# A change to a kernel

A Trainium2 kernel in raw Bass. Each change is traced through the code before it is run; then its result is given, and at the end why.

## The inputs

From the reference program:

~~~python
D_MODEL = 1024
BATCH = 1
SEQ = 256
DEPTH = 2
HEAD_DIM = 64
A_Q_HEADS = 8
A_KV_HEADS = 2
A_BLOCK = 128
WINDOW = 128
ROPE_THETA = 10000.0
B_HEADS = 8
GRID_W = 64
NA_MAX_KH = 8
NA_KW = 16
NA_QBLOCK_W = 16
NA_SPAN_W = 2 * NA_KW
A_Q_DIM = A_Q_HEADS * HEAD_DIM
A_KV_DIM = A_KV_HEADS * HEAD_DIM
B_DIM = B_HEADS * HEAD_DIM
ATTN_IN = A_Q_DIM + 2 * A_KV_DIM + 3 * B_DIM
ATTN_OUT = A_Q_DIM + B_DIM
SSM_D_INNER = 2 * D_MODEL
SSM_HEAD_DIM = 64
SSM_HEADS = SSM_D_INNER // SSM_HEAD_DIM
SSM_GROUPS = 8
SSM_STATE = 128
SSM_CONV = 5
SSM_CHUNK = 128
SSM_CONV_DIM = SSM_D_INNER + 2 * SSM_GROUPS * SSM_STATE
SSM_IN = SSM_D_INNER + SSM_CONV_DIM + 2 * SSM_HEADS
D_FF = 4 * D_MODEL
DN_ALPHA = (2 * DEPTH) ** 0.25
DN_BETA = (8 * DEPTH) ** -0.25
LN_EPS = 1e-5
RMS_EPS = 1e-5
NEG_INF = -1e30
N_ATTN_LAYERS = (DEPTH + 1) // 2
N_SSM_LAYERS = DEPTH // 2
MIX_WIDTH = D_MODEL
CONV_CH = MIX_WIDTH // 2
CONV_GROUPS = 8
CONV_K = 31
DIFF_WIDTH = MIX_WIDTH - CONV_CH
D_FF_2 = 2816
def setup_inputs(seed=0):
    out = dict(first_inputs(seed))
    for name, value in second_inputs(seed + 1).items():
        if name != "x":
            out[name + "_2"] = value
    return out
def setup_inputs(seed=0):
    import zlib
    import numpy as np
    out = dict(_drawn_inputs(seed))
    spreads = {}
    factors = {'attn_sink': 8.0,
     'attn_rpb': 8.0,
     'ssm_conv_b': 4.026,
     'ssm_D': 4.839,
     'ffn1_norm_2': 4.919,
     'mix_norm_2': 2.914,
     'conv_norm_2': 20.475,
     'q_norm_2': 6.886,
     'k_norm_2': 7.37,
     'lambda_q2_2': 6.746,
     'lambda_k2_2': 3.6,
     'subln_norm_2': 18.095,
     'ffn2_norm_2': 6.152,
     'conv_b_2': 5.845,
     'lambda_q1_2': 5.435}
    for name, (base, spread) in spreads.items():
        noise = np.random.default_rng([zlib.crc32(name.encode()), seed]).standard_normal(out[name].shape)
        drawn = base * np.exp(spread * noise) if base else spread * noise
        out[name] = __import__('jax').numpy.asarray(drawn.astype(out[name].dtype))
    for name, factor in factors.items():
        out[name] = (out[name] * factor).astype(out[name].dtype)
    return out
~~~

## The kernel

This version passes the check below. Parts that the changes do not touch are left out, as marked.

~~~python
from contextlib import ExitStack
import math
import numpy as np
import concourse.bass as bass
from concourse import mybir
F32 = mybir.dt.float32
F32R = mybir.dt.float32r
ACT = mybir.ActivationFunctionType
ALU = mybir.AluOpType
AX = mybir.AxisListType
P = 128
T = 256
# ... lines 13 to 26 left out
DI = 2 * D
# ... lines 28 to 75 left out
LN_NAMES = ["ln1_0", "ln2_0", "ln1_1", "ffn1_0"]
LN_COUNT = {n: i + 1 for i, n in enumerate(LN_NAMES)}
# ... lines 78 to 86 left out
for _n, _w in (("ident", P), ("rot", P), ("dup0", P), ("rdup0", P), ("dup1", P), ("rdup1", P),
# ... lines 88 to 93 left out
def shape_constants():
# ... lines 95 to 100 left out
    put("ident", eye)
# ... lines 102 to 154 left out
def two_blocks(nc, A, out):
    with ExitStack() as ctx:
        def sb(name, shape, dt=F32):
            return ctx.enter_context(nc.sbuf_tensor(name, shape, dt))
        def sem(name):
            return ctx.enter_context(nc.semaphore(name))
# ... lines 161 to 174 left out
        ident = sb("ident", [P, P])
# ... lines 176 to 191 left out
        pg = ctx.enter_context(nc.psum_tensor("pg", [P, 4, 512], F32))
        class Carve:
            def __init__(self, at=0):
                self.at = at
            def __call__(self, *shape):
# ... lines 197 to 202 left out
                elif len(shape) == 3:
# ... lines 204 to 240 left out
        xs = cv(TT, DI)
# ... lines 242 to 310 left out
        def turn_out(name, b):
            if name in by_columns:
                return (pg[:, 2, :], pg[:, 3, :], acc[:, 0, :], acc[:, 2, :])[b]
            return pg[:, b % 4, :]
# ... lines 315 to 375 left out
        turned = sem("turned")
        gained = sem("gained")
# ... lines 378 to 389 left out
        rope_done = sem("rope_done")
        score_done = sem("score_done")
        score_taken = sem("score_taken")
        max_ready = sem("max_ready")
        exp_done = sem("exp_done")
        p_ready = sem("p_ready")
        pT_done = sem("pT_done")
        pt_ready = sem("pt_ready")
        pv_done = sem("pv_done")
        ot_hi = sem("ot_hi")
        ot_ready = sem("ot_ready")
        act_done = sem("act_done")
        h32_ready = sem("h32_ready")
        h_hi = sem("h_hi")
        h_sum = sem("h_sum")
        gate_lo = sem("gate_lo")
        gate_sum = sem("gate_sum")
        gate_taken = sem("gate_taken")
        rstd_ready = sem("rstd_ready")
        rstd_spread = sem("rstd_spread")
        rb_ready = sem("rb_ready")
        up_lo = sem("up_lo")
        h_ready = sem("h_ready")
        stored = sem("stored")
        dt_sum = sem("dt_sum")
        dt_soft = sem("dt_soft")
        dt_ready = sem("dt_ready")
        dt_ln = sem("dt_ln")
        g_ready = sem("g_ready")
        sums_ready = sem("sums_ready")
        decay_turned = sem("decay_turned")
        decay_ready = sem("decay_ready")
        sel_ready = sem("sel_ready")
        conv_done = sem("conv_done")
        conv_silu = sem("conv_silu")
        first_tile = sem("first_tile")
        xsT_done = sem("xsT_done")
        xs_ready = sem("xs_ready")
        z_ready = sem("z_ready")
        cb_done = sem("cb_done")
        skip_ready = sem("skip_ready")
        diff_done = sem("diff_done")
        e_ready = sem("e_ready")
        e_sum = sem("e_sum")
        m_ready = sem("m_ready")
        head_done = sem("head_done")
        y_gated = sem("y_gated")
        y_added = sem("y_added")
        y_stat = sem("y_stat")
        y_moved = sem("y_moved")
# ... lines 440 to 445 stand in the diff
        rel_sum = sem("rel_sum")
        rel_row = sem("rel_row")
        rel_out = sem("rel_out")
        gate_raw = sem("gate_raw")
        mix_rstd = sem("mix_rstd")
        mix_spread = sem("mix_spread")
        mix_rb = sem("mix_rb")
        gate_ready = sem("gate_ready")
        u_ready = sem("u_ready")
        qk_sq = sem("qk_sq")
        qk_sum = sem("qk_sum")
        qk_std = sem("qk_std")
        qk_rstd = sem("qk_rstd")
        qk_exp = sem("qk_exp")
        qk_spread = sem("qk_spread")
        qk_ready = sem("qk_ready")
        v_ready = sem("v_ready")
        sc2_done = sem("sc2_done")
        sc2_taken = sem("sc2_taken")
        mx2_ready = sem("mx2_ready")
        ex2_done = sem("ex2_done")
        mix_ready = sem("mix_ready")
        mixT_done = sem("mixT_done")
        mixT_ready = sem("mixT_ready")
        o2_done = sem("o2_done")
        osq_std = sem("osq_std")
        o2_norm = sem("o2_norm")
        oT_done = sem("oT_done")
        o2_hi = sem("o2_hi")
        o2_ready = sem("o2_ready")
        cconv = sem("cconv")
        diag_ready = sem("diag_ready")
        pe_conv = sem("pe_conv")
        csq = sem("csq")
        csum = sem("csum")
        cstd = sem("cstd")
        crstd = sem("crstd")
        cspread = sem("cspread")
        cnorm = sem("cnorm")
        c_hi = sem("c_hi")
        c_ready = sem("c_ready")
        def at(base, it, per):
            return base if it is None else base + it * per
        def head_pair(n):
            c = 2 * ((n - 4) // 2)
            return K2[:, c:c + 2, :].rearrange("p c t -> p (c t)")
        def padded_queries(n, m):
            c = 2 * ((n - 4) // 2)
            return Q2[m * HD:(m + 1) * HD, m, c:c + 2, :].rearrange("p c t -> p (c t)")
        class Link:
# ... lines 496 to 522 left out
        def _(sp):
# ... lines 524 to 568 left out
            for n, c in enumerate(SSM_COLS):
                if n == DT_AT:
                    load(U_SSM + n, v_ssm[:, :, c:c + 64], width=KC * 64)
                elif n > DT_AT:
# ... lines 573 to 592 left out
        def _(pool):
# ... lines 594 to 667 left out
            for g in range(SG):
                b = g % 2
                pool.wait_ge(xs_ready, g + 1)
                for h in range(g * GH, (g + 1) * GH):
                    pool.wait_ge(e_ready, 2 * h + 2)
                    e = E[:, h % 4, 0:4:3, :]
                    pool.tensor_tensor(e, e, E[:, h % 4, 4:6, :], ALU.add).then_inc(e_sum, 1)
                    t = h % GH
                    if t < TT:
                        if g >= 2 and t == 0:
                            pool.wait_ge(y_gated, g - 1)
                        xg = xs[:, t, g * U:g * U + U].rearrange("p (h e) -> p h e", h=GH)
                        ds = d_skip[:, g * GH:(g + 1) * GH]
                        pool.tensor_tensor(xD[b][:, t, :].rearrange("p (h e) -> p h e", h=GH), xg,
                                           ds.unsqueeze(2).broadcast_to([P, GH, HD]), ALU.mult).then_inc(skip_ready, 1)
            pool.wait_ge(norm_ready, NORM_AT["ln1_1"] + 2)
            pool.dma_start(rel[0:BUCKETS, :], A["rel_bias_2"]).then_inc(lam_in, 16)
            for i, n in enumerate(("lambda_q1_2", "lambda_q2_2")):
                pool.dma_start(lam_q[:, 2 * i:2 * i + 2, :], A[n].unsqueeze(0).broadcast_to([P, DEPTH, HD])) \
                    .then_inc(lam_in, 16)
            for i, n in enumerate(("lambda_k1_2", "lambda_k2_2")):
                pool.dma_start(lam_k[:, 2 * i:2 * i + 2, :], A[n].unsqueeze(0).broadcast_to([P, DEPTH, HD])) \
                    .then_inc(lam_in, 16)
            pool.wait_ge(h_ready, HG_MLP[1] + 3)
            settle(2, "ln1_1")
            rows_load(3)
            pool.wait_ge(rel_row, 1)
            pool.dma_start(rel_dram, rvec[0:DH, :]).then_inc(rel_out, 16)
            pool.wait_ge(rel_out, 16)
            for h in range(DH):
                for off, k0, n in ((128, 0, 128), (0, 128, 256)):
                    src = bass.AP(rel_dram.tensor, rel_dram.offset + h * 384 + off, [[1, P], [1, n]])
                    pool.dma_start(rbias[:, h, k0:k0 + n], src).then_inc(bias_in, 16)
            for h in range(DH):
                pool.wait_ge(bias_evac, h + 1)
                if h == 0:
                    pool.wait_ge(const_in, CONST_BLK)
                pool.tensor_tensor(rbias[:, h, :], rbias[:, h, :], blk_const("causal"), ALU.add) \
                    .then_inc(bias_ready, 1)
            for l in range(DEPTH):
                if l == 0:
                    split(U_FFN[0] + 1)
                for u in range(U_MIX[l] + 2, U_MIX_OUT[l] + OUT_UNITS):
                    split(u)
        @block.scalar
        def _(act):
            link = Link(act, act_link)
            def split(u, it=None, per=0):
                if u >= N_UNITS:
                    return
                act.wait_ge(raw_ready[u % RING], at(16 * (u // RING + 1), it, 16 * per // RING))
                if u >= RING:
                    act.wait_ge(unit_done, at(u - RING + 1, it, per))
                act.copy(w_hi[:, u % RING, :], w_raw[:, u % RING, :]).then_inc(hi_ready, 1)
            def turn(name, gain, bias):
                turn_banks(name, gain, bias, 0, TURN_CHUNKS[TURNS.index(name)] // 2)
# ... lines 724 to 740 stand in the diff
                for t in range(TT):
                    act.wait_ge(var_ready, 2 * (k - 1) + t + 1)
                    act.activation(std[:, t:t + 1], mv[:, t, 1:2], ACT.Sqrt, bias=lnb[:, 0:1]) \
                        .then_inc(std_ready, 1)
                    if t == 0:
                        link(act.activation(part[:, 0:1], mv[:, 0, 0:1], ACT.Identity, scale=-1.0))
                        act.wait_ge(norm_ready, NORM_AT[LN_NAMES[k - 1]] + 1)
                        link(act.activation(part[:, 1:2], part[:, 0:1], ACT.Identity, scale=rstd[:, 0:1]))
                        for a in range(2):
                            cols = slice(a * 512, a * 512 + 512)
                            act.activation(xn[:, 0, cols], X[:, 0, cols], ACT.Identity, scale=rstd[:, 0:1],
                                           bias=part[:, 1:2]).then_inc(norm_first, 1)
            def turn_columns(name, gain, base):
                def square(q):
                    t, a = quarters(True)[q]
                    act.wait_ge(x_new, base + q + 1)
                    link(act.activation(scrap[q], X[:, t, a * 512:(a + 1) * 512].rearrange("p (a n) -> p a n", a=2),
                                        ACT.Square, accum_out=ssum[:, q:q + 1]))
                    if a == 0:
                        link(act.activation(part[:, t:t + 1], ssum[:, q:q + 1], ACT.Identity, scale=1.0 / D,
                                            bias=lnb[:, 1:2]))
                    else:
                        act.activation(std[:, t:t + 1], ssum[:, q:q + 1], ACT.Sqrt, bias=part[:, t:t + 1],
                                       scale=1.0 / D).then_inc(std_ready, 1)
                square(0)
                turn_banks(name, gain, None, 0, 2)
                square(1)
                square(2)
                turn_banks(name, gain, None, 2, 4)
                square(3)
            def rms_tile(t, src_ready, base):
                for a in range(2):
                    q = 2 * t + a
                    act.wait_ge(src_ready, base + q + 1)
                    link(act.activation(scrap[q], X[:, t, a * 512:(a + 1) * 512].rearrange("p (a n) -> p a n", a=2),
                                        ACT.Square, accum_out=ssum[:, q:q + 1]))
                    if a == 0:
                        link(act.activation(part[:, t:t + 1], ssum[:, q:q + 1], ACT.Identity, scale=1.0 / D,
                                            bias=lnb[:, 1:2]))
                act.activation(std[:, t:t + 1], ssum[:, q:q + 1], ACT.Sqrt, bias=part[:, t:t + 1],
                               scale=1.0 / D).then_inc(std_ready, 1)
            def hidden(h, u_in, it=None, per_h=0, per_u=0, b=0):
                act.wait_ge(unit_done, at(u_in + 1, it, per_u))
                act.copy(act_pair, low_half(b)).then_inc(act_done, 1)
            def gate_low(u_in, it=None, per_u=0, b=0):
                act.wait_ge(unit_done, at(u_in + 1, it, per_u))
                act.copy(act_pair, low_half(b)).then_inc(gate_lo, 1)
            def gate_silu(h, it=None, per_h=0):
                act.wait_ge(gate_sum, at(h - HG_FFN[0] + 1, it, per_h))
                act.activation(act_buf[:, :], act_buf[:, :], ACT.Silu).then_inc(act_done, 1)
# ... lines 791 to 873 left out
            act.dma_start(ident[:, :], A["consts"][:, 0:P]).then_inc(ident_in, 16)
# ... lines 875 to 907 left out
            for n in range(A_UNITS):
# ... lines 909 to 918 left out
                elif n == 1:
                    act.copy(q_raw[:, 1, 0:T], bank[:, 0:T])
                    act.copy(q_raw[:, 1, T:2 * T], acc[:, 2, 0:T]).then_inc(attn_evac, 1)
                elif n == 2:
                    act.copy(k_raw, bank[:, 0:T])
                    act.copy(va, bank[:, T:2 * T].rearrange("p (t n) -> p t n", t=TT)).then_inc(attn_evac, 1)
                elif n < 5:
                    act.copy(QT[:, 4 + 2 * (n - 3):6 + 2 * (n - 3), :].rearrange("p c (r x) -> p c r x", x=GRID_W),
                             mirrored(bank, 2)).then_inc(attn_evac, 1)
                elif n < 7:
                    act.copy(KT[:, 2 + 2 * (n - 5):4 + 2 * (n - 5), :], pair).then_inc(attn_evac, 1)
                elif n == 8:
# ... lines 931 to 972 left out
            act.copy(ident_r[:, :], ident[:, :]).then_inc(sel_ready, 1)
# ... lines 974 to 1029 left out
            def squares(g):
                act.wait_ge(y_gated, g + 1)
                for t in range(TT):
                    ins = act.activation(scrap[3].rearrange("p a n -> p (a n)")[:, t * U:(t + 1) * U],
                                         xs[:, t, g * U:g * U + U], ACT.Square, accum_out=ysq[:, t, g:g + 1])
# ... lines 1035 to 1058 left out
            for l in range(DEPTH):
# ... lines 1060 to 1069 left out
                def diag_taps(j):
                    for k in range(DIAGS[j], DIAGS[j + 1]):
                        wc = COL["conv_w"] + l * P + 4 * k + 3
                        ins = act.activation(diag_tap(k), ident[:, :], ACT.Identity, scale=pcol[:, wc:wc + 1])
# ... lines 1074 to 1152 left out
                for t in range(TT):
                    ins = act.activation(cdev[:, t:t + 1], square_sum(t), ACT.Sqrt, bias=lnb[:, 1:2], scale=1.0 / CCH)
                ins.then_inc(cstd, 1)
                link(act.activation(part[:, 0:1], lnb[:, 0:1], ACT.Silu))
                for i, (a, z) in enumerate(((0, 1), (1, 2), (2, 4))):
                    act.wait_ge(cnorm, 3 * l + i + 1)
                    for c in range(a, z):
                        k = COL["conv_norm"] + 4 * l + c
                        ins = act.activation(c32[:, c, :], osq[c // 2][:, c % 2, :], ACT.Silu, scale=pcol[:, k:k + 1])
                    link(ins)
                    act.copy(op_hi[:, 8 + a:8 + z, :], c32[:, a:z, :]).then_inc(c_hi, 1)
                    if i == 0:
                        act.wait_ge(unit_done, u + 10)
                        act.activation(V2[:, 1, :], acc[:, 1, :], ACT.Identity, scale=rstd[:, 1:2]) \
                            .then_inc(v_ready, 1)
                exp_step(4)
                exp_step(5)
                split(o + 2)
                exp_step(6)
                exp_step(7)
                link(act.activation(part[:, 0:1], lnb[:, 0:1], ACT.Sqrt))
                turned_mix(2)
                o2_square(l, 0)
                o2_root(l, 0)
                turned_mix(3)
                o2_high(l, 0)
                split(o + 3)
                o2_square(l, 1)
                o2_root(l, 1)
                o2_high(l, 1)
                for n in range(2, OUT_UNITS):
                    split(U_MIX_OUT[l] + n + 2)
                turn_columns(f"ffn2_{l}", COL["ffn2"] + 8 * l, 4 * (5 + 3 * l))
                swiglu(U_FFN[2 * l + 1], HG_FFN[2 * l + 1])
        @block.vector
        def _(dve):
            link = Link(dve, dve_link)
            def split(u, it=None, per=0):
                if u >= N_UNITS or it is None and by_pool(u):
                    return
                dve.wait_ge(hi_ready, at(u + 1, it, per))
                if it is None and by_pool(u - 1):
                    dve.wait_ge(lo_ready, u)
                s = u % RING
                dve.tensor_tensor(w_lo[:, s, :], w_raw[:, s, :], w_hi[:, s, :].bitcast(F32), ALU.subtract) \
                    .then_inc(lo_ready, 1)
            def turn(name, gain=None, u_next=None):
                turn_banks(name, gain, 0, TURN_CHUNKS[TURNS.index(name)] // 2)
                if u_next is not None:
                    split(u_next)
# ... lines 1203 to 1209 stand in the diff
                    if name in LN_COUNT and b == 0:
                        for c in range(2):
                            if c == 0:
                                dve.wait_ge(half_gained, LN_COUNT[name])
                            else:
                                dve.wait_ge(gained, k + 1)
                            link(dve.tensor_copy(op_hi[:, c, :], turn_buf[:, 0, c, :]))
                            ins = dve.tensor_tensor(op_lo[:, c, :], turn_buf[:, 0, c, :], op_hi[:, c, :].bitcast(F32),
                                                    ALU.subtract)
                            if c == 0:
                                ins.then_inc(half_ready, 1)
                    elif name in LN_COUNT:
                        link(dve.tensor_copy(hi, turn_buf[:, b % 2, :, :]))
                        ins = dve.tensor_tensor(op_lo[:, dst, :], turn_buf[:, b % 2, :, :], hi.bitcast(F32),
# ... lines 1224 to 1231 stand in the diff
                            if c == 0:
                                ins.then_inc(y_half, 1)
                    elif gain is None:
                        ins = dve.tensor_tensor(op_lo[:, dst, :], turn_out(name, b).rearrange("p (c t) -> p c t", c=2),
                                                hi.bitcast(F32), ALU.subtract)
                    else:
                        for c in range(2):
                            j = 2 * b + c
                            ins = dve.scalar_tensor_tensor(out=op_lo[:, j, :],
                                                           in0=turn_out(name, b)[:, c * T:(c + 1) * T],
                                                           scalar=pcol[:, gain + j:gain + j + 1],
                                                           in1=op_hi[:, j, :].bitcast(F32),
                                                           op0=ALU.mult, op1=ALU.subtract)
                    ins.then_inc(xt_ready, 1)
            def bank_done(u_last, k, q):
                if q < 3:
                    dve.wait_ge(sum_done, 3 * (k - 1) + q + 1)
                else:
                    dve.wait_ge(unit_done, u_last + 1)
            def rstd_make(k, t):
                dve.wait_ge(std_ready, 2 * (k - 1) + t + 1)
                link(dve.reciprocal(rstd[:, t:t + 1], std[:, t:t + 1]))
            def ln(u_last, k, apply):
                if k > 1:
                    dve.wait_ge(x_settled, 2 * (k - 1))
                for q in range(4):
                    t, a = q // 2, q % 2
                    bank_done(u_last, k, q)
                    x = X[:, t, a * 512:(a + 1) * 512]
                    dve.scalar_tensor_tensor(out=x, in0=x, scalar=ALPHA, in1=acc[:, q, :], op0=ALU.mult,
                                             op1=ALU.add).then_inc(x_new, 1)
                    if q == 2:
                        dve.wait_ge(std_ready, 2 * (k - 1) + 1)
                        dve.reciprocal(rstd[:, 0:1], std[:, 0:1]).then_inc(norm_ready, 1)
                    dve.wait_ge(x_new, 4 * (k - 1) + q + 1)
                    ins = dve.bn_stats(stats[:, t, a, :], x)
                    if a == 1:
                        link(ins)
                        dve.bn_aggr(mv[:, t, :], stats[:, t, :, :].rearrange("p a n -> p (a n)")) \
                            .then_inc(var_ready, 1)
                apply(k, 1)
            def normalise(k, t):
                rstd_make(k, t)
                parts = KC // 2
                w = D // parts
                for i in range(parts):
                    dve.tensor_scalar(xn[:, t, i * w:(i + 1) * w], X[:, t, i * w:(i + 1) * w], mv[:, t, 0:1],
                                      rstd[:, t:t + 1], ALU.subtract, ALU.mult).then_inc(norm_ready, 1)
            def settle(k, t):
                if t == 0:
# ... lines 1282 to 1384 left out
            def xs_evac(dve, j):
                dve.wait_ge(xsT_done, j + 1)
                dve.tensor_copy(xs[:, :, j * U:j * U + U], acc[:, 2 + j % 2, :].rearrange("p (t n) -> p t n", t=TT)) \
# ... lines 1388 to 1563 left out
            def y_add(g):
                dve.wait_ge(head_done, GH * (g + 1))
                dve.wait_ge(skip_ready, TT * (g + 1))
                dve.tensor_tensor(xs[:, :, g * U:g * U + U], acc[:, g % 2, :].rearrange("p (t n) -> p t n", t=TT),
                                  xD[g % 2], ALU.add).then_inc(y_added, 1)
            def y_gate(g):
                dve.wait_ge(y_added, g + 1)
                dve.wait_ge(z_ready, Z_UNITS // 2)
                yg = xs[:, :, g * U:g * U + U]
                dve.tensor_tensor(yg, yg, silz[:, :, g * U:g * U + U], ALU.mult).then_inc(y_gated, 1)
            def y_stats(g, t):
                dve.wait_ge(y_gated, g + 1)
                dve.bn_stats(ystat[:, t, g, :], xs[:, t, g * U:g * U + U]).then_inc(y_stat, 1)
# ... lines 1577 to 1606 left out
            def group_norm(g0, g1):
                for g in range(g0, g1):
                    for t in range(TT):
                        ins = dve.tensor_scalar(xs[:, t, g * U:g * U + U], xs[:, t, g * U:g * U + U],
# ... lines 1611 to 1830 left out
        def _(pe):
# ... lines 1832 to 1861 left out
            def project_fresh(u, fresh):
                take(u)
                for k0, k1 in LN_STEPS:
                    for c in range(2):
                        for k in range(k0, k1):
                            if c == 0 and k == 0:
                                pe.wait_ge(gained, TURN_BANK[fresh] + 1)
                                pe.wait_ge(half_ready, LN_COUNT[fresh])
                            elif c == 0 and (k == 1 or k % 2 == 0):
# ... lines 1871 to 1893 left out
            def project_pair(u, b, it=None, per=0, fresh=None, between=None, halves=False):
                take(u, it, per)
                if fresh in LN_COUNT:
# ... lines 1897 to 1899 left out
                for c, k0, k1 in order:
# ... lines 1901 to 1903 left out
                    for k in range(k0, k1):
                        if fresh in LN_COUNT and c == 0 and k == 0:
                            pe.wait_ge(gained, TURN_BANK[fresh] + 1)
                            pe.wait_ge(half_ready, LN_COUNT[fresh])
                        elif fresh and c == 0 and (k % 2 == 0 or fresh in LN_COUNT and k == 1):
# ... lines 1909 to 1929 left out
                        for t in range(TT):
                            for h in range(2):
                                ins = add(k, t, h)
                else:
                    for q, (t, h) in enumerate(quarters(columns is not None)):
                        for k in range(2):
                            if q == 2 and k == 1 and columns is not None:
                                turn_half(columns, 0)
                            ins = add(k, t, h)
                        if q < 3:
                            ins.then_inc(sum_done, 1)
                ins.then_inc(unit_done, 1)
            def output_part(u, chunk, i, first, last):
                k, t, h = i // 4, i // 2 % 2, i % 2
                ts = slice(t * P, t * P + P)
                o = k * D + h * 512
                return three(acc[:, 2 * t + h, :], wslice(u, o, o + 512),
                             (op_hi[:, chunk + k, ts], op_lo[:, chunk + k, ts]), first and k == 0, last and k == 1,
                             swap=True)
            def turn_chunk(src, j, t):
                o = pg[:, j // 2 % 4, (j % 2) * T + t * P:(j % 2) * T + t * P + P]
                return pe.transpose(o, src[:, t, j * P:(j + 1) * P], ident[:, :])
            def sums_before(name):
                l = int(name[-1])
                return 4 * (3 * l + {"ffn1": 3, "mix": 4, "ffn2": 5}[name[:-2]])
            def turn_half(name, a):
                for b in (2 * a, 2 * a + 1):
                    for t in range(TT):
                        pe.wait_ge(x_new, sums_before(name) + 2 * a + t + 1)
                        for j in (2 * b, 2 * b + 1):
                            o = (j % 2) * T + t * P
                            ins = pe.transpose(turn_out(name, b)[:, o:o + P], X[:, t, j * P:(j + 1) * P], ident[:, :])
                    ins.then_inc(turned, 1)
            def turn(name, src):
                n = TURNS.index(name)
                ready = NORM_AT[name]
                for t in range(TT):
                    for j in range(KC):
                        if name in LN_COUNT and t == 0 and j % 4 == 0:
                            pe.wait_ge(norm_first, 2 * LN_COUNT[name] - 1 + j // 4)
                        if NORM_PARTS[n] > 2 and t == 1 and j % 2 == 0:
                            pe.wait_ge(norm_ready, ready + 2 + j // 2)
                        ins = turn_chunk(src, j, t)
                        if t == 1 and j % 2 == 1:
                            ins.then_inc(turned, 1)
                    if name in LN_COUNT and t == 0:
                        warm(acc[:, 0, :], 3)
            def turn_group(g):
                pe.wait_ge(norm_ready, NORM_AT["y"] + g + 1)
                if g >= 4:
# ... lines 1980 to 1986 stand in the diff
                if between:
                    between()
                def groups(u1, h1, it=None, first=False, last=False):
                    for j in range(3):
                        if j or last:
                            pe.wait_ge(h32_ready, at(h1 + j, it, 3))
                        project_pair(u1 + 2 * j, 2 if j == 0 and not last else 0, it, 6)
                        pe.wait_ge(h_ready, at(h1 + j, it, 3))
                        if first and between and j == 0:
                            pe.wait_ge(rel_row, 1)
                        output(u1 + 1 + 2 * j, 8, first and j == 0, False, it, 6)
                groups(u0 + 1, h0 + 1, first=True)
                with pe.Fori(0, (G1 - 1) // 3 - 2) as it:
                    groups(u0 + 7, h0 + 4, it)
                if late:
                    late(0)
                groups(u0 + 2 * G1 - 7, h0 + G1 - 3, last=True)
                if late:
                    late(2)
                pe.wait_ge(h_ready, h0 + G1)
                output(u0 + 2 * G1 - 1, 10, False, True)
            def swiglu(u0, h0, fresh, columns=None):
                project_pair(u0, FRESH if fresh in LN_COUNT else 0, fresh=fresh, halves=True,
                             between=(lambda: turn_half(fresh, 1)) if fresh in by_columns else None)
                def spread_rstd():
                    pe.wait_ge(rstd_ready, (h0 - HG_FFN[0]) // G2 + 1)
                    for t in range(TT):
                        ins = pe.matmul(acc[:, 1, t * P:(t + 1) * P], rstd[:, t:t + 1].broadcast_to([P, P]),
                                        ident[:, :], start=True, stop=True)
                    ins.then_inc(rstd_spread, 1)
                late = fresh in LN_COUNT
                project_pair(u0 + 1, 2, between=None if late else spread_rstd)
                def group(u, h, it=None, first=False):
                    if not (first and late):
                        pe.wait_ge(gate_taken, at(h - HG_FFN[0], it, 1))
                    project_pair(u, 0, it, 3, between=spread_rstd if first and late else None)
                    pe.wait_ge(h_sum, at(h, it, 1))
                    project_pair(u + 1, 2, it, 3)
                    pe.wait_ge(h_ready, at(h, it, 1))
                    output(u + 2, 8, first, False, it, 3)
                group(u0 + 2, h0 + 1, first=True)
                with pe.Fori(0, G2 - 3) as it:
                    group(u0 + 5, h0 + 2, it)
                group(u0 + 3 * G2 - 4, h0 + G2 - 1)
                pe.wait_ge(h_ready, h0 + G2)
                output(u0 + 3 * G2 - 1, 10, False, True, columns=columns)
            def warm(bank, n):
                for _ in range(n):
                    pe.matmul(bank, zeros[:, 0:1].broadcast_to([P, P]), zeros[:, 0:1].broadcast_to([P, 512]),
                              start=True, stop=True)
# ... lines 2037 to 2047 left out
            def key_spread(j):
# ... lines 2049 to 2051 left out
                for c in range(2):
                    for t in range(TT):
                        k = (c * TT + t) * 2
                        ins = pe.matmul(spread_bank(j)[:, c * T + t * P:c * T + t * P + P],
                                        hexp[:, j % 2, k * HD:(k + 2) * HD], ident[:, :], start=True, stop=True)
# ... lines 2057 to 2070 left out
            def turn_x(a):
                for t in range(TT):
                    pe.wait_ge(x_in[2 * a + t], 16)
                    for j in range(4 * a, 4 * a + 4):
                        ins = turn_chunk(X, j, t)
                        if t == 1 and j % 2 == 1:
                            ins.then_inc(turned, 1)
# ... lines 2078 to 2099 left out
            def prob_turn(h):
# ... lines 2101 to 2104 left out
                for kt in range(TT):
                    for qt in range(TT):
                        ins = pe.transpose(pg[:, 0, kt * T + qt * P:kt * T + qt * P + P],
                                           prob[:, h % 4, qt, kt * P:kt * P + P], ident[:, :])
                ins.then_inc(pT_done, 1)
            def prob_turn_pair(h):
# ... lines 2111 to 2113 left out
                for g in (h, h + 1):
                    for kt in range(TT):
                        for qt in range(TT):
                            for r in range(2):
                                last = g > h and kt == TT - 1 and qt == TT - 1
                                rows, o = slice(r * HD, r * HD + HD), (g % 2) * T + (kt * TT + qt) * HD
                                ins = pe.transpose(acc[:, 1 + r, o:o + HD],
                                                   prob[rows, g % 4, qt, kt * P:kt * P + P], ident[rows, rows])
# ... lines 2122 to 2137 left out
            def par_turn(b0, b1):
                for b in range(b0, b1):
                    r = ROW_BLOCKS[b]
                    pe.transpose(par_block(b)[:, 0:r], prow[0:r, b, :], ident[0:r, 0:r]).then_inc(par_turned, 1)
            for n in range(A_UNITS):
# ... lines 2143 to 2156 left out
                elif n >= 7:
                    project_wide(u, n - 7, (1, 0), first_tile if n == 8 else None, attn_evac if n == 7 else None, 7,
                                 beside)
                elif n < 2:
# ... lines 2161 to 2261 left out
            for n in range(len(SSM_COLS)):
                u = U_SSM + n
                bank = pg[:, n % 4, :]
                if n >= 4:
                    if n < CONV_UNITS:
                        pe.wait_ge(conv_done, n - 3)
                    elif n > DT_AT:
# ... lines 2269 to 2276 left out
                elif n > DT_AT:
                    project_wide(u, z % 2, (z // 2 % 2 * 2, z // 2 % 2 * 2 + 1))
                elif n == 0:
# ... lines 2280 to 2282 left out
                if n == DT_AT + 7:
                    pe.wait_ge(sums_ready, 1)
                    for t in range(TT):
                        ins = pe.transpose(acc[:, 1, t * 64:t * 64 + 64], dt_a[:, t * P:t * P + P], ident[0:64, 0:64])
                    ins.then_inc(decay_turned, 1)
                if XS_AT <= n < XS_AT + Z_UNITS:
# ... lines 2289 to 2292 left out
                    for t in range(TT):
                        for c in range(2):
                            ins = pe.transpose(acc[:, 2 + j % 2, t * U + c * P:t * U + c * P + P],
                                               xsT[:, j % 2, c, t * P:t * P + P], ident[:, :])
# ... lines 2297 to 2308 left out
                    if h >= 2:
                        pe.wait_ge(e_ready, 2 * (h - 2) + d + 1)
                    g = g_pair[:, :, :, :].rearrange("p t a n -> p (t a n)")[:, (1 - d) * P:(4 - d) * P]
                    pe.matmul(o, select[:, r:r + 1].broadcast_to([P, P]), g, start=True, stop=False)
                    o = o.rearrange("p (a n) -> p a n", n=P)[:, 0:3:2, :]
                    pe.matmul(o, ident_r[:, :], neg_tri[:, d:d + 1, :].broadcast_to([P, 2, P]), start=False,
                              stop=True).then_inc(diff_done, 1)
            def y(h):
                g = h // GH
                e0 = (h % GH) * HD
                pe.wait_ge(m_ready, h + 1)
                if h % GH == 0 and g >= 2:
                    pe.wait_ge(y_gated, g - 1)
                for lt, terms in enumerate((((0, 0), (2, 1)), ((1, 0), (3, 1)))):
                    for i_, (a, st) in enumerate(terms):
                        ins = pe.matmul(acc[:, g % 2, lt * U + e0:lt * U + e0 + HD], E[:, h % 4, a, :],
                                        xs[:, st, h * HD:(h + 1) * HD], start=i_ == 0, stop=i_ == 1)
                ins.then_inc(head_done, 1)
            pe.wait_ge(z_ready, Z_UNITS // 2 - 1)
            pe.wait_ge(xs_ready, 8)
            pe.wait_ge(g_ready, 1)
            pe.wait_ge(sel_ready, 1)
            cb(0)
            diff(0)
            pe.wait_ge(z_ready, Z_UNITS // 2)
            diff(1)
            for h in range(SH):
                if h == 0:
                    warm(acc[:, 3, :], 5)
                if h + 2 < SH:
                    if (h + 2) % GH == 0:
                        cb((h + 2) // GH)
                    diff(h + 2)
                if h == 0:
                    warm(acc[:, 3, :], 5)
                if h == SH - 1:
                    warm(pg[:, 0, :], 4)
                y(h)
            turn_group(0)
            pe.wait_ge(y_added, SG - 1)
            warm(acc[:, 0, :], 3)
            for n in range(DI // U - 1):
                u = U_SSM_OUT + n
                take(u)
                if n == 0:
                    pe.wait_ge(y_half, 1)
                else:
                    pe.wait_ge(xt_ready, TURN_BANK["y"] + n + 1)
                for i in range(8):
                    if n == 0 and i == 1:
# ... lines 2359 to 2365 stand in the diff
                    ins = output_part(u, 2 * n, i, n == 0, False)
                ins.then_inc(unit_done, 1)
            pe.wait_ge(xt_ready, TURN_BANK["y"] + SG)
            output(U_SSM_OUT + SG - 1, 2 * (SG - 1), False, True)
            warm(pg[:, 3, :], 4)
            turn("ln1_1", xn)
            def distance_bias():
                pe.wait_ge(lam_in, 80)
                pe.wait_ge(const_in, CONST_BLK)
                pe.matmul(acc[0:DH, 0, 0:384], rel[0:BUCKETS, :], blk_const("buckets")[0:BUCKETS, :], start=True,
                          stop=True).then_inc(rel_sum, 1)
            def bias_strips(h0):
                pe.wait_ge(bias_in, 16 * (2 + DH * 2))
                if h0:
                    pe.wait_ge(bias_evac, h0)
                for h in (h0, h0 + 1):
                    pe.matmul(pg[:, 2 + h % 2, 0:384], blk_const("flip"), rbias[:, h, :], start=True, stop=True) \
                        .then_inc(bias_flipped, 1)
            mlp(U_MLP[1], HG_MLP[1], "ln1_1", distance_bias, bias_strips)
            for l in range(DEPTH):
                if l == 0:
                    pe.wait_ge(bias_evac, DH)
                    warm(pg[:, 3, :], 4)
                    turn("ffn1_0", xn)
                swiglu(U_FFN[2 * l], HG_FFN[2 * l], f"ffn1_{l}", f"mix_{l}")
                def score2(s):
                    h, m = s // 2, s % 2
                    if s < 2:
                        pe.wait_ge(qk_sq, 4 * l + 1 + s)
                    else:
                        pe.wait_ge(sc2_taken, 8 * l + s - 1)
                    if s % DH == 0:
                        pe.wait_ge(qk_ready, 2 * l + s // DH + 1)
                    pe.matmul(pg[:, s % 2, 0:P], Q2[:, m, h, 0:P], K2[:, h, 0:P], start=True, stop=True)
                    pe.matmul(pg[:, s % 2, P:384], Q2[:, m, h, P:T], K2[:, h, :], start=True, stop=True) \
                        .then_inc(sc2_done, 1)
                def mix_turn(h):
                    k = DH * l + h
                    pe.wait_ge(mix_ready, k + 1)
                    if h == 0:
                        pe.wait_ge(qk_std, 4 * l + 4)
                    if k >= 1:
                        pe.wait_ge(mixT_ready, k)
                    for o in (0, P, 2 * P):
                        ins = pe.transpose(pg[:, 2, o:o + P], pmix[:, k % 2, o:o + P], ident[:, :])
                    ins.then_inc(mixT_done, 1)
                def conv_taps(k0, k1):
                    for k in range(k0, k1):
                        if k == 0:
# ... lines 2415 to 2430 left out
                def conv_spread():
                    pe.wait_ge(crstd, l + 1)
                    for t in range(TT):
                        ins = pe.matmul(acc[:, 3, t * P:(t + 1) * P], cdev[:, t:t + 1].broadcast_to([P, P]),
                                        ident[:, :], start=True, stop=True)
                    ins.then_inc(cspread, 1)
                def o2_turn(a):
                    pe.wait_ge(o2_norm, 2 * l + a + 1)
                    for h in (2 * a, 2 * a + 1):
                        for t in range(TT):
                            o = (h % 2) * T + t * P
                            ins = pe.transpose(oT_bank(a)[:, o:o + P], O2[:, h, t * P:(t + 1) * P], ident[:, :])
# ... lines 2443 to 2455 left out
                def spread_tokens():
                    pe.wait_ge(mix_rstd, l + 1)
                    for t in range(TT):
                        ins = pe.matmul(acc[:, 3, t * P:(t + 1) * P], rstd[:, t:t + 1].broadcast_to([P, P]),
                                        ident[:, :], start=True, stop=True)
                    ins.then_inc(mix_spread, 1)
                first_gate(U_MIX[l])
                for n in range(1, 8):
# ... lines 2464 to 2466 left out
                    elif n in (5, 7):
# ... lines 2468 to 2567 left out
~~~

## The check

Each version is built for the chip and then run in the instruction-level simulator with its race detector on. The run must end, and the outputs must be finite and agree with the reference within bounds. A version can fail by a data race, a semaphore race, a deadlock, NaN or inf, wrong values, a read of memory that it has not written, or a refusal by the build. The simulator fills memory that was never written with NaN and refuses most reads of bytes that still belong to an earlier tile.

## Change 1, to the kernel above

~~~diff
--- before.py
+++ after.py
@@ -440,6 +440,10 @@
         y_sq = sem("y_sq")
         y_std = sem("y_std")
         y_half = sem("y_half")
+        y_high = sem("y_high")
+        y_turned = sem("y_turned")
+        def y_first(c):
+            return pg[:, c, 0:T]
         lam_in = sem("lam_in")
         lam_sum = sem("lam_sum")
         lam_exp = sem("lam_exp")
@@ -724,17 +728,25 @@
             def turn_banks(name, gain, bias, b0, b1):
                 for b in range(b0, b1):
                     k = TURN_BANK[name] + b
-                    act.wait_ge(turned, k + 1)
+                    if name == "y" and b == 0:
+                        act.wait_ge(y_turned, 1)
+                    else:
+                        act.wait_ge(turned, k + 1)
                     if bias is not None and b >= 2:
                         act.wait_ge(xt_ready, k - 1)
                     for c in range(2):
                         j = 2 * b + c
+                        if name == "y" and j == 1:
+                            act.wait_ge(turned, k + 1)
                         ins = act.activation(op_hi[:, j, :] if bias is None else turn_buf[:, b % 2, c, :],
+                                             y_first(c) if name == "y" and b == 0 else
                                              turn_out(name, b)[:, c * T:(c + 1) * T], ACT.Identity,
                                              scale=1.0 if gain is None else pcol[:, gain + j:gain + j + 1],
                                              bias=0.0 if bias is None else pcol[:, bias + j:bias + j + 1])
                         if name in LN_COUNT and j == 0:
                             ins.then_inc(half_gained, 1)
+                        if name == "y" and j == 0:
+                            ins.then_inc(y_high, 1)
                     ins.then_inc(gained, 1)
             def ln_std(k):
                 link(act.activation(part[:, 0:1], lnb[:, 0:1], ACT.Sqrt))
@@ -1203,7 +1215,9 @@
             def turn_banks(name, gain, b0, b1):
                 for b in range(b0, b1):
                     k = TURN_BANK[name] + b
-                    if name not in LN_COUNT or b:
+                    if name == "y" and b == 0:
+                        dve.wait_ge(y_high, 1)
+                    elif name not in LN_COUNT or b:
                         dve.wait_ge(gained, k + 1)
                     dst = slice(2 * b, 2 * b + 2)
                     hi = op_hi[:, dst, :]
@@ -1224,8 +1238,10 @@
                                                 ALU.subtract)
                     elif name == "y" and b == 0:
                         for c in range(2):
+                            if c == 1:
+                                dve.wait_ge(gained, k + 1)
                             ins = dve.scalar_tensor_tensor(out=op_lo[:, c, :],
-                                                           in0=turn_out(name, b)[:, c * T:(c + 1) * T],
+                                                           in0=y_first(c),
                                                            scalar=pcol[:, gain + c:gain + c + 1],
                                                            in1=op_hi[:, c, :].bitcast(F32),
                                                            op0=ALU.mult, op1=ALU.subtract)
@@ -1980,7 +1996,12 @@
                     pe.wait_ge(xt_ready, TURN_BANK["y"] + g - 3)
                 for c in range(2):
                     for t in range(TT):
-                        ins = turn_chunk(xs, 2 * g + c, t)
+                        if g == 0:
+                            ins = pe.transpose(y_first(c)[:, t * P:(t + 1) * P], xs[:, t, c * P:(c + 1) * P], ident[:, :])
+                        else:
+                            ins = turn_chunk(xs, 2 * g + c, t)
+                    if g == 0 and c == 0:
+                        ins.then_inc(y_turned, 1)
                 ins.then_inc(turned, 1)
             def mlp(u0, h0, fresh, between=None, late=None):
                 project_pair(u0, FRESH, fresh=fresh)
@@ -2359,7 +2380,7 @@
                         pe.wait_ge(y_added, SG)
                     if n == 0 and i == 4:
                         pe.wait_ge(xt_ready, TURN_BANK["y"] + 1)
-                    if n == 0 and i == 3:
+                    if n == 0 and i == 4:
                         turn_group(1)
                     if i == 4 and n + 2 < SG:
                         turn_group(n + 2)
~~~

### Trace

1. The hunks in order.
- Hunk 1 adds semaphores `y_high` and `y_turned`, and `y_first(c)` = `pg[:, c, 0:T]`: columns 0 to 255 of bank 0 for c=0 and of bank 1 for c=1. `pg` is [128, 4, 512] fp32, so each index is one 2 KiB bank.
- Hunk 2, ScalarE `turn_banks`: for "y", b=0, the first wait becomes `y_turned` ≥ 1, a wait on `turned` ≥ k+1 goes before j=1, the source becomes `y_first(c)`, and j=0 increments `y_high`.
- Hunk 3, VectorE: for "y", b=0, the first wait becomes `y_high` ≥ 1.
- Hunk 4, VectorE: `gained` ≥ k+1 is waited before c=1, and `in0` becomes `y_first(c)`.
- Hunk 5, TensorE `turn_group(0)`: transposes write `y_first(c)`, and the last one of c=0 increments `y_turned`.
- Hunk 6: `turn_group(1)` moves from i=3 to i=4 of n=0.

2. Operands and counts. Let K = `TURN_BANK["y"]`. Each new transpose writes [128, 128] fp32 at columns t·128 of one bank, from `xs[:, t, c*P:(c+1)*P]`. The old `turn_chunk(xs, 2*0+c, t)` read `src[:, t, j*P:(j+1)*P]` with j=c, so the data is identical. ScalarE and VectorE may read PSUM, and the `scalar_tensor_tensor` has one PSUM tensor, `in0`. Two more semaphores are small against the 256 on the core, of which some are reserved. Does any instruction get two increments? The `y_turned` one is on (c=0, t=1) and the `turned` one on (c=1, t=1). On ScalarE j=0 carries `y_high`; `half_gained` needs `name in LN_COUNT`, and "y" is not in `LN_NAMES`. j=1 carries `gained`. Each new semaphore gets exactly one increment, and the totals of `turned`, `gained`, `xt_ready` and `y_half` are unchanged.

3. Group 0, bank 0. TensorE writes columns 0:128 and 128:256, then `y_turned` = 1. The Trainium skill, "PSUM — Partial Sum Buffer", states that matmuls start and complete in program order, so both writes have landed. ScalarE reads bank 0 after `act.wait_ge(y_turned, 1)`, while TensorE writes c=1 into bank 1, a different bank. VectorE reads bank 0 and `op_hi[:, 0, :]` after `dve.wait_ge(y_high, 1)`, which is attached to the activation that wrote `op_hi[:, 0, :]`. ScalarE's next read is in bank 1, so the two engines never share bank 0.

4. Group 0, bank 1. ScalarE j=1 waits `turned` ≥ K+1, raised by the last c=1 transpose. VectorE c=1 waits `gained` ≥ K+1, raised by that activation, so ScalarE's read of bank 1 and its write of `op_hi[:, 1, :]` are complete. VectorE's c=1 instruction then raises `xt_ready` to K+1.

5. Later writers of bank 1. `turn_chunk` writes `pg[:, j // 2 % 4, ...]` with j=2g+c, so group g uses bank g % 4. Group 1 overwrites bank 1, columns 0 to 511, including `y_first(1)`. Is it ordered after both readers? At n=0, i=4 the printed order is `pe.wait_ge(xt_ready, TURN_BANK["y"] + 1)`, then `turn_group(1)`, then `turn_group(n + 2)` = group 2. The wait covers VectorE's c=1 read directly, and ScalarE's read through `gained`. At the old place, i=3, it would have preceded that wait; at i=4 it follows it.

6. Later trips. n=0: groups 1 and 2 into banks 1 and 2, `turned` = K+2, K+3, the same order as before. n=1 waits `xt_ready` ≥ K+2 and turns group 3 into bank 3. n=2 turns group 4 into bank 0 after `xt_ready` ≥ K+3. n=3 turns group 5 into bank 1 under `xt_ready` ≥ K+5−3 = K+2, group 1's last read. n=5 turns group 7 (SG = 8 by `SSM_GROUPS`; `DI // U - 1` = 7 trips); n=6 turns none. `output_part` writes only `acc`.

7. Deadlock from the move? `turn_group(1)` now needs `xt_ready` ≥ K+1 first. That needs `gained` ≥ K+1, which needs `turned` ≥ K+1, raised in `turn_group(0)` before the loop. A cycle would need VectorE's b=0 step to sit behind a wait on `turned` ≥ K+2; `turn_banks` runs b ascending on both engines, and b=1 depends on K+2 only afterwards. At i=0 `y_half` comes from VectorE's c=0, which needs only `y_high`. `output_part` i=0 to 3 has k=0 and reads `op_hi`/`op_lo[:, 0]`; `y_half` covers both through `y_high`. i=4 to 7 read chunk 1 after `xt_ready` ≥ K+1.

8. Earlier users of bank 1. This is the new exposure: `turn_group(0)` now writes bank 1 directly after `y(SH-1)`, while earlier the first write there came at i=3 of n=0, behind `pe.wait_ge(y_added, SG)`. Who read bank 1 last?
- The projections into `pg` finish before the head loop, under `z_ready` waits.
- `diff` writes an output `o` and `cb` some bank; the lines defining both banks are left out.
- Printed chain for `diff`: it waits `e_ready` ≥ 2(h−2)+d+1 before reuse, so the `e_ready` producer is the reader. GpSimd waits `e_ready` ≥ 2h+2 before raising `e_sum`. `y(31)` waits `m_ready` ≥ 32 and reads `E[:, 3]`, which must hold the exponentials of head 31, `e_ready` = 64. If `m_ready` follows `e_sum`, every read of a `diff` bank is complete before `y(31)`; the `m_ready` lines are left out.
- `m_ready` ≥ 32 is the last head's count, so a `cb` read made by the instruction raising it is covered as well.
- `y_add` reads `acc[:, g % 2, :]`, not `pg`, so the remaining VectorE work for group 7 is in other banks.
- `turn_group(0)` also waits `norm_ready` ≥ `NORM_AT["y"]` + 1, unchanged.
No printed line reads `pg[:, 1]` between `y(31)` and the new transposes.

9. Earlier waits lost? ScalarE j=0 now starts two transposes sooner. It writes `op_hi[:, 0, :]`, whose earlier TensorE readers precede `turn_group(0)` in matmul order and complete before `y_turned`. VectorE c=0 writes `op_lo[:, 0, :]` behind the same chain. The `warm(pg[:, 0, :], 4)` matmuls precede the transposes on TensorE; `warm(acc[:, 0, :], 3)` touches neither bank. Columns 256:512 of bank 0 are no longer written for group 0, and both readers were redirected to `y_first`, so nothing printed reads them. Transposes do not accumulate here, and every byte read is written first.

10. Weighing. No certain fault appears in the printed lines. The riskiest new access is the reuse of bank 1 by group 1, closed by `pe.wait_ge(xt_ready, TURN_BANK["y"] + 1)` standing just before `turn_group(1)`. The residual risk is the earlier write to bank 1 against a reader in the omitted `cb`/`diff` code, which `pe.wait_ge(m_ready, h + 1)` at h=31 appears to cover. The version is expected to pass.

Verdict before the run: it passes the check (chance of passing: 88 in 100).

### Result

The version passed the check.

## Why change 1 passed

A near version failed with a data race:

~~~text
PsumBankConflict: PSUM bank conflict (core 0): DVE READ(pg) and the earlier Activation READ(pg) both use PSUM bank 4, partitions 0-31, and nothing orders them: the earlier instruction is Activation instruction #408 and engine DVE is only synchronized with Activation instructions through #407.
Prior Instruction I-1566 : ACT Activation out=[dt.float32r@op_set+512:[[8192, 128], [1, 256]]] in=[dt.float32@pg_set+256:[[2048, 128], [1, 256]], 0, dt.float32@pcol_set+113:[[640, 128], [1, 1]], 0] func=ActivationFunctionType.Identity  update:S[gained]++1
[cut]
~~~

From that version to this one:

~~~diff
--- before.py
+++ after.py
@@ -442,4 +442,7 @@
         y_half = sem("y_half")
         y_high = sem("y_high")
+        y_turned = sem("y_turned")
+        def y_first(c):
+            return pg[:, c, 0:T]
         lam_in = sem("lam_in")
         lam_sum = sem("lam_sum")
@@ -726,10 +729,16 @@
                 for b in range(b0, b1):
                     k = TURN_BANK[name] + b
-                    act.wait_ge(turned, k + 1)
+                    if name == "y" and b == 0:
+                        act.wait_ge(y_turned, 1)
+                    else:
+                        act.wait_ge(turned, k + 1)
                     if bias is not None and b >= 2:
                         act.wait_ge(xt_ready, k - 1)
                     for c in range(2):
                         j = 2 * b + c
+                        if name == "y" and j == 1:
+                            act.wait_ge(turned, k + 1)
                         ins = act.activation(op_hi[:, j, :] if bias is None else turn_buf[:, b % 2, c, :],
+                                             y_first(c) if name == "y" and b == 0 else
                                              turn_out(name, b)[:, c * T:(c + 1) * T], ACT.Identity,
                                              scale=1.0 if gain is None else pcol[:, gain + j:gain + j + 1],
@@ -1233,5 +1242,5 @@
                                 dve.wait_ge(gained, k + 1)
                             ins = dve.scalar_tensor_tensor(out=op_lo[:, c, :],
-                                                           in0=turn_out(name, b)[:, c * T:(c + 1) * T],
+                                                           in0=y_first(c),
                                                            scalar=pcol[:, gain + c:gain + c + 1],
                                                            in1=op_hi[:, c, :].bitcast(F32),
@@ -1988,5 +1997,10 @@
                 for c in range(2):
                     for t in range(TT):
-                        ins = turn_chunk(xs, 2 * g + c, t)
+                        if g == 0:
+                            ins = pe.transpose(y_first(c)[:, t * P:(t + 1) * P], xs[:, t, c * P:(c + 1) * P], ident[:, :])
+                        else:
+                            ins = turn_chunk(xs, 2 * g + c, t)
+                    if g == 0 and c == 0:
+                        ins.then_inc(y_turned, 1)
                 ins.then_inc(turned, 1)
             def mlp(u0, h0, fresh, between=None, late=None):
@@ -2367,5 +2381,5 @@
                     if n == 0 and i == 4:
                         pe.wait_ge(xt_ready, TURN_BANK["y"] + 1)
-                    if n == 0 and i == 3:
+                    if n == 0 and i == 4:
                         turn_group(1)
                     if i == 4 and n + 2 < SG:
~~~

The weak place is VectorE's early start. After `dve.wait_ge(y_high, 1)` only ScalarE's j=0 activation is complete, and j=1 may still be reading PSUM. The Trainium skill, "PSUM — Partial Sum Buffer", states the deciding rule: two engines in one bank and quadrant collide even when both read, and even on disjoint columns.

In the near version both halves came from `turn_out(name, b)[:, c * T:(c + 1) * T]`, one bank. The message names I-1566, reading `pg_set+256` and raising `gained`: that is j=1. The VectorE read is cut from the message, but it is ordered only through #407, the activation before j=1. In that version c=1 already waits on `gained`, which j=1 raises, so the read is c=0. Offset 256 in a row of 2048 elements lies in `pg[:, 0]`, so that is the message's bank 4. The original kernel was protected by `dve.wait_ge(gained, k + 1)` ahead of both reads.

`y_first(c)` = `pg[:, c, 0:T]` separates the halves. VectorE's c=0 reads `pg[:, 0]` while ScalarE reads `pg[:, 1]`, and c=1 waits on `gained`. ScalarE's j=0, released by `y_turned`, likewise overlaps no TensorE write to `pg` other than the transposes into `pg[:, 1]`.

Group 1 reuses `pg[:, 1]`, so `turn_group(1)` now follows `pe.wait_ge(xt_ready, TURN_BANK["y"] + 1)`. No run is shown that leaves it at i=3 with `y_first` in place; the near version had it at i=3, but there group 0 did not use `pg[:, 1]`.

On a chip. No chip run of this version is shown, and a pass in the simulator leaves that open.

The trace in hindsight. Step 3 decided it: VectorE reads `pg[:, 0]` after `y_high` while ScalarE's next read is in `pg[:, 1]`. Steps 4 and 5 closed the second bank. Step 10 ranked the reuse by group 1 as riskiest; the near run failed at step 3's pair instead.

Step 8 rested on left-out lines: the `cb` and `diff` banks and the `m_ready` producer. Step 6 inferred SG = 8 and U = 256, and step 2's single increments assumed one call for "y", b=0. The pass settles these doubts for the simulator only.

To carry over. When a wait is relaxed so that VectorE starts on one half of a PSUM result while ScalarE still reads the other, check that the halves lie in different banks or quadrants, since disjoint columns and read-only access do not protect them. If a half moves to another bank, check that the bank's next writer stands behind a wait that covers both readers.
